# Sharing the weight low-part computation of the second block's first FFN up-projection between the Pool engine and accumulating DMAs

A Trainium2 kernel in raw Bass, reviewed for correctness before it was run.

## The reference

~~~python
import math
import jax, jax.numpy as jnp
from jax import lax
import numpy as np
D_MODEL = 1024
BATCH = 1
SEQ = 512
DEPTH = 1
CHUNK = 64
HEAD_DIM = 64
N_HEADS_FOX = 8
N_HEADS_CHUNK = 8
WIDTH_FOX = N_HEADS_FOX * HEAD_DIM
WIDTH_CHUNK = N_HEADS_CHUNK * HEAD_DIM
LEFT_CHUNKS = 8
BAND_CHUNKS = LEFT_CHUNKS + 1
REL_CLIP = 128
Q_BLOCK = 128
D_FF = 2816
CONV_WIDTH = 3
LN_EPS = 1e-5
N_MOD = 6
PROJ_SIZES = (WIDTH_FOX, WIDTH_FOX, WIDTH_FOX, N_HEADS_FOX,
              WIDTH_CHUNK, WIDTH_CHUNK, WIDTH_CHUNK, D_MODEL, D_MODEL)
PROJ_COLS = sum(PROJ_SIZES)
def _layer_norm(x, gain=None, bias=None):
    xf = x.astype(jnp.float32)
    mu = jnp.mean(xf, axis=-1, keepdims=True)
    var = jnp.mean(jnp.square(xf - mu), axis=-1, keepdims=True)
    y = (xf - mu) * lax.rsqrt(var + LN_EPS)
    if gain is not None:
        y = y * gain.astype(jnp.float32) + bias.astype(jnp.float32)
    return y.astype(x.dtype)
def _forgetting_attention(q, k, v, f_logit):
    b, s, h, dh = q.shape
    n_blk = s // Q_BLOCK
    log_f = jax.nn.log_sigmoid(f_logit.astype(jnp.float32))
    cum = jnp.cumsum(log_f, axis=1).transpose(0, 2, 1)
    scale = 1.0 / math.sqrt(dh)
    k_pos = jnp.arange(s)
    q_blocks = q.reshape(b, n_blk, Q_BLOCK, h, dh).transpose(1, 0, 2, 3, 4)
    cum_blocks = cum.reshape(b, h, n_blk, Q_BLOCK).transpose(2, 0, 1, 3)
    neg = jnp.finfo(jnp.float32).min
    def block(args):
        qb, cq, i = args
        q_pos = i * Q_BLOCK + jnp.arange(Q_BLOCK)
        logits = jnp.einsum('bqhd,bkhd->bhqk', qb, k).astype(jnp.float32) * scale
        logits = logits + cq[:, :, :, None] - cum[:, :, None, :]
        mask = k_pos[None, :] <= q_pos[:, None]
        logits = jnp.where(mask[None, None], logits, neg)
        p = jax.nn.softmax(logits, axis=-1).astype(v.dtype)
        return jnp.einsum('bhqk,bkhd->bqhd', p, v)
    out = lax.map(block, (q_blocks, cum_blocks, jnp.arange(n_blk)))
    return out.transpose(1, 0, 2, 3, 4).reshape(b, s, h * dh)
def _chunk_band_attention(q, k, v, rel_table):
    b, s, h, dh = q.shape
    n_c = s // CHUNK
    band = BAND_CHUNKS * CHUNK
    qc = q.reshape(b, n_c, CHUNK, h, dh)
    pad = ((0, 0), (LEFT_CHUNKS, 0), (0, 0), (0, 0), (0, 0))
    kp = jnp.pad(k.reshape(b, n_c, CHUNK, h, dh), pad)
    vp = jnp.pad(v.reshape(b, n_c, CHUNK, h, dh), pad)
    band_idx = jnp.arange(n_c)[:, None] + jnp.arange(BAND_CHUNKS)[None, :]
    kb = kp[:, band_idx].reshape(b, n_c, band, h, dh)
    vb = vp[:, band_idx].reshape(b, n_c, band, h, dh)
    valid = jnp.repeat(band_idx >= LEFT_CHUNKS, CHUNK, axis=1)
    q_off = LEFT_CHUNKS * CHUNK + np.arange(CHUNK)
    rel = np.clip(q_off[:, None] - np.arange(band)[None, :], -REL_CLIP, REL_CLIP) + REL_CLIP
    bias = rel_table[:, rel].astype(jnp.float32)
    scale = 1.0 / math.sqrt(dh)
    logits = jnp.einsum('bcqhd,bckhd->bchqk', qc, kb).astype(jnp.float32) * scale
    logits = logits + bias[None, None]
    logits = jnp.where(valid[None, :, None, None, :], logits, jnp.finfo(jnp.float32).min)
    p = jax.nn.softmax(logits, axis=-1).astype(v.dtype)
    out = jnp.einsum('bchqk,bckhd->bcqhd', p, vb)
    return out.reshape(b, s, h * dh)
def _causal_depthwise_conv(u, w, bias):
    s = u.shape[1]
    up = jnp.pad(u, ((0, 0), (CONV_WIDTH - 1, 0), (0, 0)))
    y = bias
    for j in range(CONV_WIDTH):
        y = y + w[j] * up[:, j:j + s]
    return y
def first_inputs(seed: int = 0) -> dict:
    key = jax.random.key(seed)
    ks = jax.random.split(key, 20)
    beta = (8.0 * DEPTH) ** -0.25
    f32 = jnp.float32
    nrm = lambda k, shape: jax.random.normal(k, shape, f32)
    col_scale = np.concatenate([
        np.ones(2 * WIDTH_FOX), beta * np.ones(WIDTH_FOX), 0.5 * np.ones(N_HEADS_FOX),
        np.ones(2 * WIDTH_CHUNK), beta * np.ones(WIDTH_CHUNK), np.ones(2 * D_MODEL)]).astype(np.float32)
    w_in = nrm(ks[2], (DEPTH, D_MODEL, PROJ_COLS)) * (D_MODEL ** -0.5) * jnp.asarray(col_scale)
    b_f = jnp.linspace(1.0, 5.0, N_HEADS_FOX, dtype=f32)[None, :] + 0.1 * nrm(ks[3], (DEPTH, N_HEADS_FOX))
    rel_bias = 0.5 * nrm(ks[4], (DEPTH, N_HEADS_CHUNK, 2 * REL_CLIP + 1))
    w_br_fox = nrm(ks[5], (DEPTH, WIDTH_FOX, D_MODEL)) * WIDTH_FOX ** -0.5
    w_br_chunk = nrm(ks[6], (DEPTH, WIDTH_CHUNK, D_MODEL)) * WIDTH_CHUNK ** -0.5
    w_out = nrm(ks[7], (DEPTH, D_MODEL, D_MODEL)) * (D_MODEL ** -0.5) * beta
    w_up = nrm(ks[8], (DEPTH, D_MODEL, 2 * D_FF)) * D_MODEL ** -0.5
    conv_w = 0.3 * nrm(ks[9], (DEPTH, CONV_WIDTH, 2 * D_FF)) + jnp.array([0.0, 0.0, 1.0], f32)[None, :, None]
    conv_b = 0.01 * nrm(ks[10], (DEPTH, 2 * D_FF))
    w_down = nrm(ks[11], (DEPTH, D_FF, D_MODEL)) * (D_FF ** -0.5) * beta
    w_ada = 0.2 * nrm(ks[12], (DEPTH, D_MODEL, N_MOD * D_MODEL)) * D_MODEL ** -0.5
    b_ada = 0.01 * nrm(ks[13], (DEPTH, N_MOD * D_MODEL))
    ln1_g = 1.0 + 0.05 * nrm(ks[14], (DEPTH, D_MODEL))
    ln1_b = 0.01 * nrm(ks[15], (DEPTH, D_MODEL))
    ln2_g = 1.0 + 0.05 * nrm(ks[16], (DEPTH, D_MODEL))
    ln2_b = 0.01 * nrm(ks[17], (DEPTH, D_MODEL))
    x = nrm(ks[0], (BATCH, SEQ, D_MODEL))
    c = nrm(ks[1], (BATCH, D_MODEL))
    return {"x": x, "c": c, "w_in": w_in, "b_f": b_f, "rel_bias": rel_bias,
            "w_br_fox": w_br_fox, "w_br_chunk": w_br_chunk, "w_out": w_out,
            "w_up": w_up, "conv_w": conv_w, "conv_b": conv_b, "w_down": w_down,
            "w_ada": w_ada, "b_ada": b_ada, "ln1_g": ln1_g, "ln1_b": ln1_b,
            "ln2_g": ln2_g, "ln2_b": ln2_b}
def first_block(x, c, w_in, b_f, rel_bias, w_br_fox, w_br_chunk, w_out, w_up, conv_w,
              conv_b, w_down, w_ada, b_ada, ln1_g, ln1_b, ln2_g, ln2_b):
    alpha = (2.0 * DEPTH) ** 0.25
    b, s, _ = x.shape
    split_points = list(np.cumsum(PROJ_SIZES)[:-1])
    cond = jax.nn.silu(c)
    for l in range(DEPTH):
        mod = cond @ w_ada[l] + b_ada[l]
        sh1, sc1, g1, sh2, sc2, g2 = jnp.split(mod[:, None, :], N_MOD, axis=-1)
        h = _layer_norm(x) * (1.0 + sc1) + sh1
        proj = h @ w_in[l]
        q_a, k_a, v_a, f_a, q_c, k_c, v_c, gate_a, gate_c = jnp.split(proj, split_points, axis=-1)
        heads_a = lambda t: t.reshape(b, s, N_HEADS_FOX, HEAD_DIM)
        heads_c = lambda t: t.reshape(b, s, N_HEADS_CHUNK, HEAD_DIM)
        o_a = _forgetting_attention(heads_a(q_a), heads_a(k_a), heads_a(v_a), f_a + b_f[l])
        o_c = _chunk_band_attention(heads_c(q_c), heads_c(k_c), heads_c(v_c), rel_bias[l])
        merged = (jax.nn.sigmoid(gate_a) * (o_a @ w_br_fox[l])
                  + jax.nn.sigmoid(gate_c) * (o_c @ w_br_chunk[l]))
        mix = merged @ w_out[l]
        x = _layer_norm(alpha * x + (1.0 + g1) * mix, ln1_g[l], ln1_b[l])
        h = _layer_norm(x) * (1.0 + sc2) + sh2
        u = _causal_depthwise_conv(h @ w_up[l], conv_w[l], conv_b[l])
        a, val = jnp.split(u, 2, axis=-1)
        y = (jax.nn.silu(a) * val) @ w_down[l]
        x = _layer_norm(alpha * x + (1.0 + g2) * y, ln2_g[l], ln2_b[l])
    return x
DEPTH_2 = 2
N_MIXERS = 2
N_META = 16
N_HEADS = 16
QK_NOPE_DIM = 64
QK_ROPE_DIM = 32
QK_HEAD_DIM = QK_NOPE_DIM + QK_ROPE_DIM
V_HEAD_DIM = 64
Q_LORA_RANK = 384
KV_LORA_RANK = 256
ROPE_THETA = 10000.0
POOL_WINDOWS = (2, 4, 8, 16)
N_POOL_GROUPS = len(POOL_WINDOWS)
POOL_GROUP_DIM = D_MODEL // N_POOL_GROUPS
NORM_EPS = 1e-6
N_MLA_LAYERS = len(range(0, DEPTH_2, N_MIXERS))
N_POOL_LAYERS = DEPTH_2 - N_MLA_LAYERS
def rmsnorm(x, g):
    xf = x.astype(jnp.float32)
    y = xf * lax.rsqrt(jnp.mean(xf * xf, axis=-1, keepdims=True) + NORM_EPS)
    return (y * g.astype(jnp.float32)).astype(x.dtype)
def rope_tables(length):
    inv = 1.0 / (ROPE_THETA ** (jnp.arange(0, QK_ROPE_DIM, 2, dtype=jnp.float32) / QK_ROPE_DIM))
    ang = jnp.arange(length, dtype=jnp.float32)[:, None] * inv[None, :]
    return jnp.cos(ang), jnp.sin(ang)
def apply_rope(x, cos, sin):
    xf = x.astype(jnp.float32)
    x1, x2 = jnp.split(xf, 2, axis=-1)
    c = cos[None, :, None, :]
    s = sin[None, :, None, :]
    return jnp.concatenate([x1 * c - x2 * s, x2 * c + x1 * s], axis=-1).astype(x.dtype)
def mla_mixer(h, w_dqkv, q_norm, w_uq, kv_norm, w_ukv, w_o, cos, sin):
    B, L, _ = h.shape
    a = h @ w_dqkv
    c_q, c_kv, k_rope = jnp.split(a, [Q_LORA_RANK, Q_LORA_RANK + KV_LORA_RANK], axis=-1)
    c_q = rmsnorm(c_q, q_norm)
    c_kv = rmsnorm(c_kv, kv_norm)
    q = (c_q @ w_uq).reshape(B, L, N_HEADS, QK_HEAD_DIM)
    q = jnp.concatenate([q[..., :QK_NOPE_DIM], apply_rope(q[..., QK_NOPE_DIM:], cos, sin)], axis=-1)
    kv = (c_kv @ w_ukv).reshape(B, L, N_HEADS, QK_NOPE_DIM + V_HEAD_DIM)
    k_nope, v = jnp.split(kv, [QK_NOPE_DIM], axis=-1)
    k_rope = apply_rope(k_rope[:, :, None, :], cos, sin)
    k = jnp.concatenate([k_nope, jnp.broadcast_to(k_rope, (B, L, N_HEADS, QK_ROPE_DIM))], axis=-1)
    scale = QK_HEAD_DIM ** -0.5
    outs = []
    for start in range(0, L, Q_BLOCK):
        end = start + Q_BLOCK
        qb = q[:, start:end]
        kb = k[:, :end]
        vb = v[:, :end]
        s = jnp.einsum('bqhd,bkhd->bhqk', qb, kb).astype(jnp.float32) * scale
        mask = jnp.arange(start, end)[:, None] >= jnp.arange(end)[None, :]
        s = jnp.where(mask[None, None], s, -jnp.inf)
        p = jax.nn.softmax(s, axis=-1).astype(vb.dtype)
        outs.append(jnp.einsum('bhqk,bkhd->bqhd', p, vb))
    o = jnp.concatenate(outs, axis=1).reshape(B, L, N_HEADS * V_HEAD_DIM)
    return o @ w_o
def pool_mixer(h, w_group, scale):
    B, L, D = h.shape
    hf = h.astype(jnp.float32).reshape(B, L, N_POOL_GROUPS, POOL_GROUP_DIM)
    csum = jnp.cumsum(hf, axis=1)
    t = jnp.arange(1, L + 1, dtype=jnp.float32)
    means = []
    for g, w in enumerate(POOL_WINDOWS):
        cg = csum[:, :, g, :]
        prev = jnp.pad(cg[:, :L - w], ((0, 0), (w, 0), (0, 0)))
        cnt = jnp.minimum(t, float(w))[None, :, None]
        means.append((cg - prev) / cnt)
    pooled = jnp.stack(means, axis=2)
    mixed = (pooled - hf).astype(h.dtype)
    y = jnp.einsum('blgc,gcd->blgd', mixed, w_group).reshape(B, L, D)
    return y * scale
def conv_ffn(h, w_up, conv_w, conv_b, w_down):
    L = h.shape[1]
    u = h @ w_up
    up = jnp.pad(u, ((0, 0), (CONV_WIDTH - 1, 0), (0, 0)))
    u = conv_b + sum(conv_w[j] * up[:, j:j + L] for j in range(CONV_WIDTH))
    gate, val = jnp.split(u, 2, axis=-1)
    return (jax.nn.silu(gate) * val) @ w_down
def second_inputs(seed: int = 0) -> dict:
    key = jax.random.key(seed)
    ks = jax.random.split(key, 24)
    f32 = jnp.float32
    def nrm(k, shape, fan_in):
        return jax.random.normal(k, shape, f32) * (fan_in ** -0.5)
    def gain(k, shape, s=0.05):
        return 1.0 + s * jax.random.normal(k, shape, f32)
    return {
        "x": jax.random.normal(ks[0], (BATCH, SEQ, D_MODEL), f32),
        "meta_tokens": jax.random.normal(ks[1], (N_META, D_MODEL), f32),
        "norm_mix_pre": gain(ks[2], (DEPTH_2, D_MODEL)),
        "norm_mix_post": gain(ks[3], (DEPTH_2, D_MODEL)),
        "norm_ffn_pre": gain(ks[4], (DEPTH_2, D_MODEL)),
        "norm_ffn_post": gain(ks[5], (DEPTH_2, D_MODEL)),
        "mla_w_dqkv": nrm(ks[6], (N_MLA_LAYERS, D_MODEL, Q_LORA_RANK + KV_LORA_RANK + QK_ROPE_DIM), D_MODEL),
        "mla_q_norm": gain(ks[7], (N_MLA_LAYERS, Q_LORA_RANK)),
        "mla_w_uq": nrm(ks[8], (N_MLA_LAYERS, Q_LORA_RANK, N_HEADS * QK_HEAD_DIM), Q_LORA_RANK),
        "mla_kv_norm": gain(ks[9], (N_MLA_LAYERS, KV_LORA_RANK)),
        "mla_w_ukv": nrm(ks[10], (N_MLA_LAYERS, KV_LORA_RANK, N_HEADS * (QK_NOPE_DIM + V_HEAD_DIM)), KV_LORA_RANK),
        "mla_w_o": nrm(ks[11], (N_MLA_LAYERS, N_HEADS * V_HEAD_DIM, D_MODEL), N_HEADS * V_HEAD_DIM),
        "pool_w_group": nrm(ks[12], (N_POOL_LAYERS, N_POOL_GROUPS, POOL_GROUP_DIM, POOL_GROUP_DIM), POOL_GROUP_DIM),
        "pool_scale": gain(ks[13], (N_POOL_LAYERS, D_MODEL), 0.1),
        "ffn_w_up": nrm(ks[14], (DEPTH_2, D_MODEL, 2 * D_FF), D_MODEL),
        "ffn_conv_w": nrm(ks[15], (DEPTH_2, CONV_WIDTH, 2 * D_FF), CONV_WIDTH),
        "ffn_conv_b": 0.01 * jax.random.normal(ks[16], (DEPTH_2, 2 * D_FF), f32),
        "ffn_w_down": nrm(ks[17], (DEPTH_2, D_FF, D_MODEL), D_FF),
    }
def second_block(x, meta_tokens, norm_mix_pre, norm_mix_post, norm_ffn_pre, norm_ffn_post,
              mla_w_dqkv, mla_q_norm, mla_w_uq, mla_kv_norm, mla_w_ukv, mla_w_o,
              pool_w_group, pool_scale, ffn_w_up, ffn_conv_w, ffn_conv_b, ffn_w_down):
    B, S, D = x.shape
    L = N_META + S
    L_pad = -(-L // Q_BLOCK) * Q_BLOCK
    meta = jnp.broadcast_to(meta_tokens.astype(x.dtype)[None], (B, N_META, D))
    h = jnp.concatenate([meta, x, jnp.zeros((B, L_pad - L, D), x.dtype)], axis=1)
    cos, sin = rope_tables(L_pad)
    for i in range(DEPTH_2):
        j = i // N_MIXERS
        a = rmsnorm(h, norm_mix_pre[i])
        if i % N_MIXERS == 0:
            m = mla_mixer(a, mla_w_dqkv[j], mla_q_norm[j], mla_w_uq[j], mla_kv_norm[j],
                          mla_w_ukv[j], mla_w_o[j], cos, sin)
        else:
            m = pool_mixer(a, pool_w_group[j], pool_scale[j])
        h = h + rmsnorm(m, norm_mix_post[i])
        f = conv_ffn(rmsnorm(h, norm_ffn_pre[i]), ffn_w_up[i], ffn_conv_w[i], ffn_conv_b[i], ffn_w_down[i])
        h = h + rmsnorm(f, norm_ffn_post[i])
    return h[:, N_META:L]
def setup_inputs(seed=0):
    out = dict(first_inputs(seed))
    for name, value in second_inputs(seed + 1).items():
        if name != "x":
            out[name + "_2"] = value
    return out
def reference(
    x, c, w_in, b_f, rel_bias, w_br_fox, w_br_chunk, w_out, w_up, conv_w, conv_b, w_down, w_ada,
    b_ada, ln1_g, ln1_b, ln2_g, ln2_b, meta_tokens_2, norm_mix_pre_2, norm_mix_post_2,
    norm_ffn_pre_2, norm_ffn_post_2, mla_w_dqkv_2, mla_q_norm_2, mla_w_uq_2, mla_kv_norm_2,
    mla_w_ukv_2, mla_w_o_2, pool_w_group_2, pool_scale_2, ffn_w_up_2, ffn_conv_w_2,
    ffn_conv_b_2, ffn_w_down_2,
):
    x = first_block(
        x, c, w_in, b_f, rel_bias, w_br_fox, w_br_chunk, w_out, w_up, conv_w, conv_b, w_down,
        w_ada, b_ada, ln1_g, ln1_b, ln2_g, ln2_b,
    )
    return second_block(
        x, meta_tokens_2, norm_mix_pre_2, norm_mix_post_2, norm_ffn_pre_2, norm_ffn_post_2,
        mla_w_dqkv_2, mla_q_norm_2, mla_w_uq_2, mla_kv_norm_2, mla_w_ukv_2, mla_w_o_2,
        pool_w_group_2, pool_scale_2, ffn_w_up_2, ffn_conv_w_2, ffn_conv_b_2, ffn_w_down_2,
    )
_drawn_inputs = setup_inputs
def setup_inputs(seed=0):
    import zlib
    import numpy as np
    out = dict(_drawn_inputs(seed))
    spreads = {}
    factors = {'rel_bias': 2.98, 'conv_b': 5.038, 'b_ada': 2.886, 'ffn_conv_b_2': 5.217}
    for name, (base, spread) in spreads.items():
        noise = np.random.default_rng([zlib.crc32(name.encode()), seed]).standard_normal(out[name].shape)
        drawn = base * np.exp(spread * noise) if base else spread * noise
        out[name] = __import__('jax').numpy.asarray(drawn.astype(out[name].dtype))
    for name, factor in factors.items():
        out[name] = (out[name] * factor).astype(out[name].dtype)
    return out
~~~

## The kernel before

This version passed the check below.

Parts that the change does not touch are left out, as marked.

~~~python
from contextlib import ExitStack
import concourse.bass as bass
from concourse import mybir
P = 128
D = 1024
KD = D // P
S1 = 512
META = 16
S2 = S1 + META
H1 = 8
H2 = 16
FF = 2816
KF = FF // P
QB = 128
RQ, RKV = 384, 256
NOPE, ROPE = 64, 32
POOLS = (2, 4, 8, 16)
ALPHA = 2.0 ** 0.25
LN_EPS, RMS_EPS = 1e-5, 1e-6
BLK = 1024
C_PAD = P - META
SHIFT = 16
RING = 4
# ... lines 24 to 26 left out
ALU = mybir.AluOpType
ACT = mybir.ActivationFunctionType
AX = mybir.AxisListType
ds = bass.ds
STAGES = [
# ... lines 32 to 36 left out
DOWN_ROWS = (1,) * (24 - KF) + (2,) * (KF - 12)
# ... lines 38 to 41 left out
NBLK = _n
NSTREAM = NBLK + RING
BATCH = {
# ... lines 45 to 52 left out
NB = {name: b for name, b, _ in STAGES}
FULL0, FREE0, _f, _u = {}, {}, 0, [0, 0, 0, 0]
TAILS = {"wo": (1, 4), "down_b": (1, 4), "pool": (0, 8), "down_c": (1, 4)}
# ... lines 56 to 59 left out
TAIL_N = {name: j for j, name in enumerate(TAILS)}
# ... lines 61 to 68 left out
FREE_END = list(_u)
# ... lines 70 to 76 left out
ATT = {"mla": (TILES2, KEYS2, S2, H2 // 2, 256)}
ORDER2 = ((0, 1, 2, 3, 4), (0, 1, 2, 4, 3))
V_PAIR = 3 * 64
V_TILE = H2 // 2 * V_PAIR
# ... lines 81 to 84 left out
V_HEAD = 64 + 1
HALF2 = 272
COL2 = 512 - HALF2
HALVES = ((0, HALF2), (HALF2, S2))
FIRST = {"up_c": META - 2, "down_c": META}
POOL_TILES = (((0, META), (META, P), (META + P, P)), ((HALF2, P), (HALF2 + P, P)))
BAND = P + 16
# ... lines 92 to 99 left out
NVEC = _v
SET_UP = 14
ADA_ORDER = (1, 0, 2, 3, 4, 5)
ADA_PE = (5, 6, 7)
ADA_DVE = KD - len(ADA_PE)
def program(nc, xT, meta, stream, ada, vecs, consts, rel, rope, yT):
    with ExitStack() as ctx:
        def sb(name, cols, dt=F32):
            return ctx.enter_context(nc.sbuf_tensor(name, [P, cols], dt))
        def region(*tensors):
            with ExitStack() as over:
                return [over.enter_context(nc.sbuf_tensor(n, [P, c], dt)) for n, c, dt in tensors]
        def sem(name):
            return ctx.enter_context(nc.semaphore(name))
        X = sb("X", KD * S2)
        w_raw = sb("w_raw", RING * BLK)
        w_hi = sb("w_hi", RING * BLK, F32R)
        w_lo = sb("w_lo", RING * BLK, F32R)
        work = sb("work", 4 * S2)
        RS = sb("RS", S2)
# ... lines 120 to 131 left out
        lnw = sb("lnw", 2 * 8 * KD + WIDE1)
        lnc = sb("lnc", 2 * 8 + 2 + 2 * KD)
        st = sb("st", 2 * 32)
        (m_out,) = region(("m_out", KD * S2, F32))
        V2, kr = region(("V2", 5 * V_TILE, F32), ("kr", S2, F32))
        (_, sqx) = region(("over_H_hi", KD * S2, F32), ("sqx", KD * S2, F32))
        H_hi = sb("H_hi", KD * S2, F32R)
        H_lo = sb("H_lo", KD * S2, F32R)
        (_, QK, XC, ada_w, ada_acc) = region(
            ("shift", SHIFT, F32), ("QK", 16 * S1, F32), ("XC", KD * S2, F32), ("ada_w", KD * D, F32),
            ("ada_acc", D, F32))
        (_, _, V_all, rel_raw, rel_hi, rel_lo, q_hi, q_lo, k_hi, k_lo, PT1, ON1, _, sel_bf, F_bf, F_tmp) = region(
            ("shift_", SHIFT, F32), ("over_QK", 16 * S1, F32), ("V_all", NQ1 * H1 * 2 * V_HEAD + 63, F32), ("rel_raw", 2 * 256, F32), ("rel_hi", 2 * 2 * 256, F32R), ("rel_lo", 2 * 2 * 256, F32R),
            ("q_hi", S1, F32R), ("q_lo", S1, F32R), ("k_hi", 2 * S1, F32R), ("k_lo", 2 * S1, F32R),
            ("PT1", 2 * 2 * S1, F32), ("ON1", 8 * P, F32), ("free_", 897, F32), ("sel_bf", 8 * P, BF16), ("F_bf", S1, BF16),
            ("F_tmp", S1, BF16))
        (O_split, mg_hi, mg_lo, gate, acc) = region(
            ("O_split", SHIFT + 16 * S1, F32R), ("mg_hi", KD * S1, F32R), ("mg_lo", KD * S1, F32R),
            ("gate", 4 * S1, F32), ("acc", 4 * S1, F32))
        mid_hi, mid_lo = region(("mid_hi", KF * S2, F32R), ("mid_lo", KF * S2, F32R))
        (Q2, K2, c_hi, c_lo, cos_t, sin_t) = region(
            ("Q2", H2 * S2, F32), ("K2", KD * S2, F32), ("c_hi", 5 * S2 + C_PAD, F32R),
            ("c_lo", 5 * S2 + C_PAD, F32R), ("cos_t", S2, F32), ("sin_t", S2, F32))
        (_, _, PT2, O2, _, q2_hi, q2_lo, k2_hi, k2_lo) = region(
            ("over_Q2", H2 * S2, F32), ("over_K2", KD * S2, F32), ("PT2", 2 * 4 * S2, F32), ("O2", S2, F32),
            ("over_c", 2560 - S2, F32), ("q2_hi", 2 * S2, F32R), ("q2_lo", 2 * S2, F32R),
            ("k2_hi", 2 * S2, F32R), ("k2_lo", 2 * S2, F32R))
        (OQ_lo, OK_hi) = region(("OQ_lo", H2 * S2 - SHIFT, F32R), ("OK_hi", SHIFT + KD * S2, F32R))
        (_, up_w_hi, up_w_lo) = region(("over_wo", (H2 + KD) * S2, F32), ("up_w_hi", RING * BLK, F32R),
                                       ("up_w_lo", RING * BLK, F32R))
        (_, up1_w_hi, up1_w_lo) = region(("shift1", SHIFT, F32), ("up1_w_hi", RING * BLK, F32R),
                                         ("up1_w_lo", RING * BLK, F32R))
        own_room = {"up_a": (up1_w_hi, up1_w_lo), "up_b": (up_w_hi, up_w_lo)}
        z_all, band_w = region(("z_all", 5 * D, F32), ("band_w", 4 * P, F32))
        (_, bands) = region(("over_mid", 2 * KF * S2, F32), ("bands", 3 * BAND, F32))
        PS = ctx.enter_context(nc.psum_tensor("PS", [P, 4, 2 * 512], F32))
        w_in = [sem(f"w_in{i}") for i in range(RING)]
        w_hi_ok, w_lo_ok = sem("w_hi_ok"), sem("w_lo_ok")
        w_used = sem("w_used")
        full = sem("full")
        free = [sem(f"free{i}") for i in range(4)]
        x_in = [sem(f"x_in{k}") for k in range(KD)]
        meta_in, vec_in = sem("meta_in"), sem("vec_in")
        cst_in, set_up, tab_in = sem("cst_in"), sem("set_up"), sem("tab_in")
        dve, act = sem("dve_step"), sem("act_step")
        ada_in = [sem(f"ada_in{i}") for i in range(KD)]
        def ada_slot(c):
            return 2 if isinstance(c, int) and c == 1 else 0
        def ada_sum(c):
            return QK[:, 0:D] if isinstance(c, int) and c == 1 else ada_acc[:, :]
        ada_used, ada_pe, ada_mm, cond_ok = sem("ada_used"), sem("ada_pe"), sem("ada_mm"), sem("cond_ok")
        shift_ok = sem("shift_ok")
        n_mean, n_xc, n_sq, n_sq_used, n_ln, n_r0, n_rs = (
            sem(s) for s in ("n_mean", "n_xc", "n_sq", "n_sq_used", "n_ln", "n_r0", "n_rs"))
        sq4_ok, sum4_ok = sem("sq4_ok"), sem("sum4_ok")
        xa_ok = sem("xa_ok")
        lnw_ok, meta_ok = sem("lnw_ok"), sem("meta_ok")
        t_ok, t_hi, h_ok = sem("t_ok"), sem("t_hi"), sem("h_ok")
        f_z, f_ln, f_ok = sem("f_z"), sem("f_ln"), sem("f_ok")
        q_ok = sem("q_ok")
        kr_ok, rope_hi, rope_lo = sem("kr_ok"), sem("rope_hi"), sem("rope_lo")
        kh_ok, kl_ok, qh_ok, ql_ok = sem("kh_ok"), sem("kl_ok"), sem("qh_ok"), sem("ql_ok")
        rel_in, rel_ok, rh_ok, rl_ok = sem("rel_in"), sem("rel_ok"), sem("rh_ok"), sem("rl_ok")
        s1_full, nmax1_ok, p1_ok = sem("s1_full"), sem("nmax1_ok"), sem("p1_ok")
        pt1_full, pt1_act, pt1_dve, pv1_done = sem("pt1_full"), sem("pt1_act"), sem("pt1_dve"), sem("pv1_done")
        inv1_ok, on1_ok, ot1_full = sem("inv1_ok"), sem("on1_ok"), sem("ot1_full")
        o1_hi, o1_lo = sem("o1_hi"), sem("o1_lo")
        stg_hi, stg_lo = sem("stg_hi"), sem("stg_lo")
        s_full, nmax_ok = sem("s_full"), sem("nmax_ok")
        p_ok = sem("p_ok")
        pt_full, pt_ok = sem("pt_full"), sem("pt_ok")
        pv_done = sem("pv_done")
        ln_ok, inv_ok, o_ok, fin_ok = sem("ln_ok"), sem("inv_ok"), sem("o_ok"), sem("fin_ok")
        pt0_ok, two_ok = sem("pt0_ok"), sem("two_ok")
        pieces_ok = sem("pieces_ok")
        o_hi, o_lo = sem("o_hi"), sem("o_lo")
        a_ok, mh_ok, ml_ok = sem("a_ok"), sem("mh_ok"), sem("ml_ok")
        y_ok, s_ok, mid_ok, midh_ok, midl_ok = (sem(s) for s in ("y_ok", "s_ok", "mid_ok", "midh_ok", "midl_ok"))
        out_done = sem("out_done")
# ... lines 211 to 296 left out
        def z_done(eng, i):
            if i == 4:
                eng.wait_ge(w_used, BLK0["pool"] + 2 + RING)
            else:
                eng.wait_ge(zt_ok, (3, 1, 2, 4)[i])
# ... lines 302 to 336 left out
        def wait_half(eng, name, s, i):
# ... lines 338 to 342 left out
            elif m < 3:
                eng.wait_ge(tail_ok[1], {"wo": 0, "down_b": 3, "down_c": 14}[name] + m + 1)
            else:
                eng.wait_ge(w_used, BLK0[name] + 2 * NB[name] + RING)
# ... lines 347 to 354 left out
        class Chain:
# ... lines 356 to 360 left out
            def wait(self, back=0):
                n = self.base + self.k - back
                self.eng.wait_ge(self.s, n if self.g is None else self.g * self.per + n)
            def turn(self, g, per):
                self.base, self.k, self.g, self.per = self.base + self.k, 0, g, per
            def end(self, turns):
                assert self.k == self.per, (self.k, self.per)
                self.base, self.k, self.g = self.base + turns * self.per, 0, None
# ... lines 369 to 413 left out
        TURNED = (slice(64, P), slice(0, 64))
        PLAIN = (slice(0, 64), slice(64, P))
# ... lines 416 to 455 left out
        def _(sp):
            for k in range(KD):
                sp.dma_start(X[:, k * S2 + META:(k + 1) * S2], xT[k]).then_inc(x_in[k], 16)
            def load_w(n, slot, at=None):
                if at is None:
                    at = n if n > BLK0["forget"] else (n + 1) % (BLK0["forget"] + 1)
                sp.wait_ge(w_lo_ok, n + 1)
                sp.dma_start(w_raw[:, slot * BLK:(slot + 1) * BLK],
                             stream[ds(at, 1)].rearrange("a p c -> p (a c)")).then_inc(w_in[slot], 16)
# ... lines 465 to 518 left out
        def _(pe):
# ... lines 520 to 533 left out
            def batch(name, bi, g, n, blocks, tiles, kks, cols, x, T, h_ready=None, between=None, place=None):
                done = 0
                for bi_, b in enumerate(blocks):
                    slot = (BLK0[name] + b) % RING
                    kk = kks[bi_] if isinstance(kks, tuple) else kks
                    pe.wait_ge(w_lo_ok, n + (b + 1 + RING))
                    for m in range(tiles):
                        if bi_ == 0:
# ... lines 542 to 736 left out
            def ada_turn(c):
# ... lines 738 to 745 left out
                else:
                    pe.wait_ge(ada_used, c * KD + (2 * ADA_DVE - KD))
                ada_rows(c, ada_sum(c), ones[:, :], not first, True).then_inc(ada_mm, 1)
            ada_turn(0)
            ada_turn(1)
# ... lines 751 to 760 left out
            with pe.Fori(0, 2) as g:
                for b in range(4):
                    slot = (BLK0["v"] + b) % RING
                    pe.wait_ge(w_lo_ok, g * 4 + (BLK0["v"] + b + 1 + RING))
                    for t in range(4):
                        if b == 0:
# ... lines 767 to 798 left out
            def w_ready(n):
                pe.wait_ge(w_lo_ok, n + 1 + RING)
            def half_block(name, b, s, rows, k0, x, start, stop, begin_tile=None, told=0, teller=None, h_wait=None,
                           cuts=None, aside=None):
# ... lines 803 to 806 left out
                for m in range(4):
                    if begin_tile is not None:
                        begin_tile(m)
                    for k in range(rows):
                        if m == 0 and h_wait is not None:
                            h_wait(k0 + k)
                        xh, xl = x(k0 + k)
# ... lines 814 to 1001 left out
            def pool_norm(s, k):
                pe.wait_ge(sqx_ok[s], TAIL_N["down_b"] * KD + k + 1)
                for i, (t0, _) in enumerate(POOL_TILES[s]):
                    o = 512 * s + i * P
# ... lines 1006 to 1009 left out
            def pool_tiles(s):
                for k in range(KD):
                    if s == 0 and k % 4 == 0:
                        pe.wait_ge(w_hi_ok, BLK0["pool"] + k // 4 + 1)
                    pe.wait_ge(xh_ok[s], TAIL_N["down_b"] * KD + k + 1)
                    for i in ((3, 4) if s else (1, 2)):
                        if s and k == 0:
# ... lines 1017 to 1033 left out
            def pool_square(s, m):
                pe.wait_ge(sqm_ok[s], TAIL0["pool"] + m + 1)
                last = pe.matmul(psum_half(0, s), ones[:, :], hf(sqx, m, s), start=m == 0, stop=m == 7)
                if m == 7:
                    last.then_inc(sum_ok[s], 1)
            def pool_half(s):
# ... lines 1040 to 1042 left out
                for m in range(8):
                    if s == 0 and m >= 2:
                        pe.wait_ge(mo_a, TAIL0["pool"] + m - 2 + 1)
                    elif s and m == 2:
                        pe.wait_ge(mo_a, TAIL0["pool"] + 8)
                    elif s and m >= 3:
                        wait_half_out(pe, "pool", 1, m - 3)
                    g, out = m // 2, pool_ps(m, s)
                    if s == 0:
# ... lines 1052 to 1094 left out
            for g in range(2):
                for b in range(4):
                    slot = (BLK0["uq"] + b) % RING
                    if g == 0 and b == 1:
                        wait_out(pe, "dqkv", 0, 3)
                        norm(2, S2, None, False, None, bank=3, square_of=lambda k: ht(K2, 2 + k, S2))
                    pe.wait_ge(w_lo_ok, g * 4 + (BLK0["uq"] + b + 1 + RING))
                    for j in range(2):
                        m = (2 * b + j) % 4
# ... lines 1104 to 1113 left out
            for b in range(2):
                slot = (BLK0["uk"] + b) % RING
                pe.wait_ge(w_lo_ok, BLK0["uk"] + b + 1 + RING)
                for m in range(4):
                    begin("uk", b, m, 0)
# ... lines 1119 to 1125 left out
            for b in range(2):
                slot = (BLK0["uv"] + b) % RING
                pe.wait_ge(w_lo_ok, BLK0["uv"] + b + 1 + RING)
                for t in range(5):
                    begin("uv", b, t, 0)
                    t0 = KEYS2[t][0]
                    for k in range(2):
                        wr = slice(slot * BLK + k * 512, slot * BLK + k * 512 + 512)
                        cs = slice((3 + k) * S2 + t0, (3 + k) * S2 + t0 + P)
                        for j, (l, r) in enumerate(((c_lo, w_hi), (c_hi, w_lo), (c_hi, w_hi))):
                            last = pe.matmul(PS[:, t % 4, 0:512], l[:, cs], r[:, wr],
                                             start=k == 0 and j == 0, stop=k == 1 and j == 2)
                    if t < 4:
                        last.then_inc(full, 1)
                last.then_inc(w_used, 1)
            for k in range(4):
                pe.wait_ge(free[k], FREE0["wo"][k] + 1)
            attention2()
            def ox2(k):
                return OK_hi[:, SHIFT + k * S2:SHIFT + (k + 1) * S2], ht(OQ_lo, 2 * k, S2)
            def ffn2(up, down, mid0):
                with pe.Fori(1, 11) as g:
                    batch(up, 0, g, g * 4 + BLK0[up], range(4), 4, 2, 4, hx(S2), S2)
                batch(down, 0, 0, BLK0[down], range(12), 4, DOWN_ROWS, 4, mid(S2), S2, (midl_ok, mid0 + 1))
                tail(down, mid(S2), DOWN_ROWS)
            def wo_place(m):
                if m in (1, 3):
                    pe.wait_ge(o_ok, 2 + 2 * H2)
            batch("wo", 0, 0, BLK0["wo"], range(4), 4, 2, 4, ox2, S2, (o_lo, 0), None, wo_place)
            tail("wo", ox2, (2,) * 4)
            sum_x_squares("wo", 0)
            sum_squares("wo", 1)
            head("up_b", "wo", 0, 0)
            head("up_b", "wo", 1, 0)
            ffn2("up_b", "down_b", KF)
            pool_tiles(0)
            pool_tiles(1)
            pool_half(0)
            pool_half(1)
            head("up_c", "pool", 0, KD)
            head("up_c", "pool", 1, KD)
            ffn2("up_c", "down_c", 2 * KF)
            sum_squares("down_c", 1)
        @block.gpsimd
        def _(gp):
            gp.sem_inc(w_lo_ok, RING)
            gp.sem_inc(fin_ok, 2)
            def lower(n, slot):
                gp.wait_ge(w_hi_ok, n + 1)
                o = slice(slot * BLK, (slot + 1) * BLK)
                gp.tensor_tensor(w_lo[:, o], w_raw[:, o], w_hi[:, o].bitcast(F32), ALU.subtract)\
                  .then_inc(w_lo_ok, 1)
            def lower_pieces(name, a=0, b=RING, told=True):
                for n in range(BLK0[name] + a, BLK0[name] + b):
                    gp.wait_ge(w_hi_ok, n + 1)
                    for j in range(4):
                        o = slice(n % RING * BLK + j * 256, n % RING * BLK + (j + 1) * 256)
                        ins = gp.tensor_tensor(w_lo[:, o], w_raw[:, o], w_hi[:, o].bitcast(F32), ALU.subtract)
                    if told:
                        ins.then_inc(w_lo_ok, 1)
                if not told:
                    ins.then_inc(pieces_ok, 1)
            def lower_ahead(name):
                hi, lo = own_room[name]
                for n in range(BLK0[name], BLK0[name] + RING):
                    gp.wait_ge(w_hi_ok, n + 1)
                    o = slice(n % RING * BLK, (n % RING + 1) * BLK)
                    gp.tensor_tensor(lo[:, o], w_raw[:, o], hi[:, o].bitcast(F32), ALU.subtract).then_inc(w_lo_ok, 1)
            def lower_blocks(a, b):
                while a % RING and a < b:
                    lower(a, a % RING)
                    a += 1
                turns = (b - a) // RING
                if turns:
                    with gp.Fori(0, turns) as g:
                        for j in range(RING):
                            lower(g * RING + (a + j), j)
                for n in range(a + turns * RING, b):
                    lower(n, n % RING)
            def lower_heads1():
                def split_q(p, i):
                    n = NQ1 * p + i
                    o = slice(i * QB, (i + 1) * QB)
                    if p:
                        gp.wait_ge(s1_full, NQ1 * (p - 1) + i + 1)
                        gp.tensor_copy(q_hi[:, o], q_raw1(p, i)).then_inc(qh_ok, 1)
                    gp.wait_ge(qh_ok, n + 1)
                    gp.tensor_tensor(q_lo[:, o], q_raw1(p, i), q_hi[:, o].bitcast(F32), ALU.subtract)\
                      .then_inc(ql_ok, 1)
                def split_k(p):
                    if p >= 2:
                        gp.wait_ge(s1_full, NQ1 * (p - 1))
# ... lines 1218 to 1241 left out
            def lower_doubled(n):
                slot = n % RING
                gp.wait_ge(w_hi_ok, n + 1)
                parts = zip(doubled(w_lo, n, slot), doubled(w_raw, n, slot), doubled(w_hi, n, slot))
                for i, ((lo, _), (_, raw), (hi, _)) in enumerate(parts):
                    ins = gp.tensor_tensor(lo, raw, hi.bitcast(F32), ALU.subtract)
                    if i == 3:
                        ins.then_inc(w_lo_ok, 1)
            def lower_qk2(p, par):
                for j, name in enumerate(("q", "k")):
# ... lines 1252 to 1257 left out
            def finish_o2(p, late):
                c = slice(256, S2) if late else slice(0, 256)
                gp.wait_ge(o_ok, part2(p, 1, late) + 2)
                if not late:
                    gp.wait_ge(o_hi, p + 1)
                gp.tensor_tensor(half2[:, c], half2[:, c], twice2[:, c], ALU.mult).then_inc(two_ok, 1)
                gp.wait_ge(two_ok, p * 2 + (late + 1))
                gp.tensor_tensor(O2[:, c], twice2[:, c], half2[:, c], ALU.subtract).then_inc(fin_ok, 1)
            def lower_o2(p):
                gp.wait_ge(o_hi, p + 2)
                gp.tensor_tensor(OQ_lo[:, ds(p * (2 * S2), S2)], O2[:, :],
                                 OK_hi[:, ds(p * S2 + SHIFT, S2)].bitcast(F32), ALU.subtract).then_inc(o_lo, 1)
            lower_blocks(0, BLK0["merge"])
            lower_heads1()
            lower_blocks(BLK0["merge"] + RING, BLK0["up_a"])
            lower_ahead("up_a")
            lower_blocks(BLK0["up_a"] + RING, BLK0["dqkv"])
            lower_pieces("dqkv")
            lower_blocks(BLK0["dqkv"] + RING, BLK0["uq"])
            for n in range(BLK0["uq"], BLK0["uk"]):
                lower_doubled(n)
            lower_blocks(BLK0["uk"], BLK0["wo"])
            gp.wait_ge(w_lo_ok, BLK0["wo"] + RING)
            for par, rows in enumerate(TURNED):
                gp.wait_ge(rope_hi, par + 1)
                gp.tensor_tensor(k2_lo[rows, par * S2:(par + 1) * S2], kr[rows, :],
                                 k2_hi[rows, par * S2:(par + 1) * S2].bitcast(F32), ALU.subtract)\
                  .then_inc(rope_lo, 1)
                gp.wait_ge(rope_lo, par + 1)
            lower_blocks(BLK0["wo"], BLK0["wo"] + 2)
            gp.wait_ge(w_lo_ok, BLK0["wo"] + 2 + RING)
            lower_qk2(0, 0)
            lower_blocks(BLK0["wo"] + 2, BLK0["wo"] + 4)
            lower_qk2(0, 1)
            lower_qk2(1, 0)
            lower_qk2(1, 1)
            with gp.Fori(1, H2 // 2 - 1) as p:
                finish_o2(p - 1, 0)
                lower_qk2(p + 1, 0)
                finish_o2(p - 1, 1)
                lower_qk2(p + 1, 1)
                lower_o2(p - 1)
            for p in (H2 // 2 - 2, H2 // 2 - 1):
                finish_o2(p, 0)
                finish_o2(p, 1)
                lower_o2(p)
            def lower_one(name, b):
                lower(BLK0[name] + b, (BLK0[name] + b) % RING)
            def add_x(name, s):
                j = TAIL_N[name]
                for k in range(KD):
                    gp.wait_ge(wm_ok[s], j * KD + k + 1)
                    x = hf(X, k, s, name)
                    gp.tensor_tensor(x, x, hf(work, k % 2, s, name), ALU.add).then_inc(xh_ok[s], 1)
            lower_blocks(BLK0["wo"] + RING, BLK0["up_b"])
            lower_ahead("up_b")
            add_x("wo", 1)
            lower_blocks(BLK0["up_b"] + RING, BLK0["pool"])
            lower_pieces("up_c", 0, 2, False)
            gp.wait_ge(pieces_ok, 1)
            gp.wait_ge(w_used, BLK0["pool"] + 2 + RING)
            gp.sem_inc(w_lo_ok, 4)
            lower_pieces("up_c", 2, 4)
            add_x("pool", 1)
            lower_blocks(BLK0["up_c"] + 4, NBLK)
        @block.scalar
        def _(act_):
            cnt_ = {"sq": 0, "xc": 0, "ln": 0, "t": 0, "four": 0}
            chain = Chain(act_, act)
            act_.sem_inc(p_ok, 2)
            def log_and_exp():
                act_.preload_act_table_set("natural_log_exp_and_others")
            def copy(out, in_, scale=1.0):
                return act_.activation(out, in_, ACT.Copy, scale=scale)
            def upper(name, b, g=0):
                n = BLK0[name] + b
                slot = n % RING
                per = NB[name]
                act_.wait_ge(w_in[slot], g * (16 * per // RING) + 16 * (n // RING + 1))
                act_.wait_ge(w_used, g * per + (n + 1))
                if isinstance(g, int) and BLK0["uq"] <= n + g * per < BLK0["uk"]:
                    for i, ((out, _), (_, raw)) in enumerate(zip(doubled(w_hi, n, slot), doubled(w_raw, n, slot))):
                        ins = copy(out, raw)
                        if i == 3:
                            ins.then_inc(w_hi_ok, 1)
                else:
                    o = slice(slot * BLK, (slot + 1) * BLK)
                    copy(w_hi[:, o], w_raw[:, o]).then_inc(w_hi_ok, 1)
            def stage(name, g=0, take=None, done=0):
                b = RING + done
                for bi, (_, end, _) in enumerate(BATCH[name]):
                    while b < end + RING:
                        upper(name, b, g)
                        b += 1
                    if take is not None:
                        take(bi)
                while b < NB[name] + RING:
                    upper(name, b, g)
                    b += 1
            def loop(name, turns, take=None, per=0):
                with act_.Fori(0, turns) as g:
                    chain.turn(g, per)
                    stage(name, g, None if take is None else lambda bi: take(g, bi))
                chain.end(turns)
            def norm(n, T, eps, src, ready, mean=False):
                if cnt_["t"]:
                    act_.wait_ge(h_ok, cnt_["t"])
                bufs = 4 if mean else 2
                for k in range(n):
                    if mean:
                        cnt_["xc"] += 1
                        act_.wait_ge(n_xc, cnt_["xc"])
                    else:
                        ready(k)
                    if k >= bufs:
                        act_.wait_ge(n_sq_used, cnt_["sq"] + 1 - bufs)
                    act_.activation(ht(work, k % bufs, T), src(k), ACT.Square).then_inc(n_sq, 1)
                    cnt_["sq"] += 1
                deviation(n, T, eps)
            def deviation(n, T, eps, bank=0, t=None):
                ln, r0 = t if t is not None else (ht(work, 2, T), ht(work, 3, T))
                act_.wait_ge(n_sq_used, cnt_["sq"])
                cnt_["ln"] += 1
                act_.activation(ln, psumT(bank, T), ACT.Ln, bias=v1("eps", eps), scale=1.0 / (n * P)).then_inc(n_ln, 1)
                act_.wait_ge(n_ln, cnt_["ln"])
                act_.activation(r0, ln, ACT.Exp, scale=-0.5).then_inc(n_r0, 1)
            def take_first(name):
                if name == "down_b":
                    act_.wait_ge(band_ok, 1)
                cnt_["four"] += 1
                def take(_):
                    for m in range(4):
                        wait_tile(act_, name, 0, m)
                        tile = full_row(m_out, m, name)
                        copy(tile, PS[:, m, COL2 + FIRST.get(name, 0):COL2 + S2]).then_inc(out_sem(name, 0, m), 1)
                        wait_out(act_, name, 0, m)
                        if m == 0:
# ... lines 1395 to 1397 left out
            def upper_ahead(before, name, i):
# ... lines 1399 to 1402 left out
                o = slice(slot * BLK, (slot + 1) * BLK)
                copy(own_room[name][0][:, o], w_raw[:, o]).then_inc(w_hi_ok, 1)
            def last_uppers(name):
                for b in range(RING, NB[name]):
# ... lines 1407 to 1409 left out
            def take_half(name, s):
                if s == 0:
                    act_.wait_ge(sum4_ok, cnt_["four"])
                for i in range(4):
                    wait_half(act_, name, s, i)
                    act_.activation(hf(work, i, s, name), psum_half(i, s, name), ACT.Square).then_inc(sqm_ok[s], 1)
                    copy(hf(m_out, i + 4, s, name), psum_half(i, s, name)).then_inc(free[i] if s else mo_a, 1)
            def root(s, c, name=None):
                act_.wait_ge(sum_ok[s], c)
# ... lines 1419 to 1427 left out
            def round_h(s, base, k):
                act_.wait_ge(th_ok[s], base + k + 1)
                copy(hf(H_hi, k, s), hf(work, k % 2, s)).then_inc(hi_ok[s], 1)
            def grow_pool(b):
                n = BLK0["pool"] + b
                slot = n % RING
                act_.wait_ge(w_in[slot], 16 * (n // RING + 1))
                for kk in range(4):
                    w = w_raw[:, slot * BLK + kk * 256:slot * BLK + (kk + 1) * 256]
                    ins = copy(w, w, v1("mix_pre", KD + 4 * b + kk))
                ins.then_inc(w_hi_ok, 1)
            def root_pool(s):
                act_.wait_ge(sum_ok[s], 4)
# ... lines 1441 to 1443 left out
            def take_z(i):
# ... lines 1445 to 1448 left out
                z_done(act_, i)
                copy(z_tile(i)[0:tn], PS[0:tn, z_psum(i), :], zroot(i)[0:tn]).then_inc(zh_ok, 1)
            def square_out(s, m):
                wait_half(act_, "pool", s, m)
                act_.activation(hf(sqx, m, s), pool_ps(m, s), ACT.Square, scale=v1("pool_scale", m))\
                    .then_inc(sqm_ok[s], 1)
            def take_out(m):
                copy(hf(m_out, m, 1), pool_ps(m, 1), v1("pool_scale", m)).then_inc(free[m % 4], 1)
            def split(n, T, hi, scale=None, shift=None):
                for k in range(n):
                    cnt_["t"] += 1
                    act_.wait_ge(t_ok, cnt_["t"])
                    if scale is not None:
# ... lines 1462 to 1464 left out
                        chain.wait()
                    copy(hi(k), ht(work, k % 2, T)).then_inc(t_hi, 1)
            def round_q1(p, i):
                copy(q_hi[:, i * QB:(i + 1) * QB], q_raw1(p, i)).then_inc(qh_ok, 1)
            def round_k1(p):
                copy(k_part1(k_hi, p), k_raw1(p)).then_inc(kh_ok, 1)
            def load_rel1(p):
                if p > FOX1:
# ... lines 1473 to 1476 left out
            def attention1():
# ... lines 1478 to 1484 left out
                def weights(n):
                    act_.wait_ge(pt1_full, 2 * n + 1)
                    if n >= 2:
                        act_.wait_ge(pv1_done, n - 1)
                    copy(pt_part1(n, 0), pt_psum1(n, 0)).then_inc(pt1_act, 1)
                def take_out(p):
                    act_.wait_ge(ot1_full, p + 1)
                    copy(o_split1(p, 0), o_turned1()).then_inc(o1_hi, 1)
                for n in range(STEPS1):
                    p, i = divmod(n, NQ1)
# ... lines 1495 to 1504 left out
            def stage_head(p, par, j):
                name = ("q", "k")[j]
                copy(head_part(name, par, 1), head_raw(name, p, par)).then_inc(stg_hi, 1)
            def attention2():
                pairs, U = H2 // 2, 10
# ... lines 1510 to 1523 left out
                def round_o(p):
                    act_.wait_ge(fin_ok, p * 2 + 4)
                    copy(OK_hi[:, ds(p * S2 + SHIFT, S2)], O2[:, :]).then_inc(o_hi, 1)
                def weights(p, t, first):
                    par = t // 5
                    act_.wait_ge(pt_full, p * U + (t + 3))
                    if not first:
                        act_.wait_ge(pv_done, part2(p, par, 0, 2))
                    copy(pt2(par, 0, 0, QB), PS[:, 2, 512 * (t % 2):512 * (t % 2) + QB]).then_inc(pt0_ok, 1)
                def step(p, t, first, last):
                    par, pos = divmod(t, 5)
# ... lines 1535 to 1589 left out
            def grow_x():
                for k in range(KD):
                    copy(x1(k), x1(k), ALPHA).then_inc(xa_ok, 1)
            def squares1(l, s, ks=range(KD)):
                for k in ks:
# ... lines 1595 to 1607 left out
            def take_row1(l, s, i):
                act_.wait_ge(row1_ok, value1(l, s, i))
                to = {2: h1(RS, 0, s), 3: gate[:, s * HALF1:(s + 1) * HALF1], 4: h1(work, 3, s)}[i]
                copy(to, spread1(i, s)).then_inc(rc1_ok, 1)
            def affine1(s, k):
                act_.wait_ge(z1_ok, tile1(1, s, k))
# ... lines 1614 to 1618 left out
            def round1(l, s, k):
                act_.wait_ge(t1_ok, tile1(l, s, k))
                w = h1(work, k % 2, s)
                if l == 0:
                    chain.done(act_.activation(w, w, ACT.Identity, bias=mod[:, 24 + k:25 + k], scale=modp[:, 32 + k:33 + k]))
                    chain.wait()
                copy(h1(H_hi, k, s), w).then_inc(hi1_ok, 1)
            def norm1(name):
                l = NORMS1[name]
# ... lines 1628 to 1696 left out
            def take_merge(g, bi):
                for m in range(4):
# ... lines 1699 to 1706 left out
                    if bi == 3:
                        act_.wait_ge(a_ok, g * 4 + (4 + m + 1))
                        copy(mg_hi[:, ds((g * 4 + m) * S1, S1)], acc[:, m * S1:(m + 1) * S1]).then_inc(mh_ok, 1)
            loop("merge", 2, take_merge)
            log_and_exp()
# ... lines 1712 to 1720 left out
            def behind_up():
# ... lines 1722 to 1725 left out
                act_.wait_ge(meta_ok, 5 + KD)
                copy(metas(H_hi), RS[:, 256:256 + KD * META].rearrange("p (k t) -> p k t", k=KD)).then_inc(meta_ok, 1)
            ffn("up_a", "down_a", S1, 0, 0, behind_first, behind_up)
            act_.wait_ge(meta_ok, 15)
# ... lines 1730 to 1757 left out
            def take_uqs(g, bi):
                take_uq(g, bi, 0)
                if (g, bi) == (0, 1):
                    for k in range(2):
                        cnt_["t"] += 1
                        act_.wait_ge(t_ok, cnt_["t"])
                        copy(ht(c_hi, 3 + k, S2), ht(K2, 2 + k, S2)).then_inc(t_hi, 1)
                take_uq(g, bi, 1)
                if (g, bi) == (0, 0):
# ... lines 1767 to 1769 left out
            def take_uk(bi):
                for m in range(4):
                    wait_tile(act_, "uk", bi, m)
                    copy(ht(K2, 4 * bi + m, S2), psum2(m)).then_inc(out_sem("uk", bi, m), 1)
                if bi == 0:
                    for par, rows in enumerate(TURNED):
                        act_.wait_ge(kr_ok, 2 * par + 2)
                        copy(k2_hi[rows, par * S2:(par + 1) * S2], kr[rows, :]).then_inc(rope_hi, 1)
            stage("uk", 0, take_uk)
            wait_out(act_, "uq", 0, 0)
# ... lines 1780 to 1847 left out
        def _(v):
# ... lines 1849 to 1855 left out
            v.sem_inc(ml_ok, 4)
            def loop(turns, per, body):
                with v.Fori(0, turns) as g:
                    chain.turn(g, per)
# ... lines 1860 to 2477 left out
            def take_out(m):
                v.wait_ge(sqm_ok[0], TAIL0["pool"] + m + 1)
                v.tensor_scalar(hf(m_out, m, 0), pool_ps(m, 0), v1("pool_scale", m), None, ALU.mult).then_inc(mo_a, 1)
            def take_dqkv(bi, m, dst):
# ... lines 2482 to 2658 left out
def kernel(**inputs):
# ... lines 2660 to 2684 left out
    args = {n: nc.dram_tensor(n, a.shape, mybir.dt.from_np(a.dtype), kind="ExternalInput").ap()
            for n, a in arrays.items()}
    yT = nc.dram_tensor("yT", (KD, P, S1), F32, kind="ExternalOutput").ap()
# ... lines 2688 to 2691 left out
~~~

## The change

In the steady turns of `up_b`, the low part of each weight block (`w_raw - w_hi`) is no longer computed by Pool alone. For odd ring slots, ACT writes the negated rounded weight into `w_lo`, and an accumulating DMA issued from Pool adds `w_raw`, leaving the same difference. Even slots keep the Pool subtraction. Pool reports a DMA-made block on `w_lo_ok` only after the DMA has landed, so the waits in SP and PE stay as they are.

~~~diff
--- before.py
+++ after.py
@@ -167,8 +167,9 @@
         PS = ctx.enter_context(nc.psum_tensor("PS", [P, 4, 2 * 512], F32))
         w_in = [sem(f"w_in{i}") for i in range(RING)]
         w_hi_ok, w_lo_ok = sem("w_hi_ok"), sem("w_lo_ok")
         w_used = sem("w_used")
+        lo_in, neg_seen = sem("lo_in"), sem("neg_seen")
         full = sem("full")
         free = [sem(f"free{i}") for i in range(4)]
         x_in = [sem(f"x_in{k}") for k in range(KD)]
         meta_in, vec_in = sem("meta_in"), sem("vec_in")
@@ -1174,8 +1175,30 @@
                 gp.wait_ge(w_hi_ok, n + 1)
                 o = slice(slot * BLK, (slot + 1) * BLK)
                 gp.tensor_tensor(w_lo[:, o], w_raw[:, o], w_hi[:, o].bitcast(F32), ALU.subtract)\
                   .then_inc(w_lo_ok, 1)
+            def lower_by_dma(n, slot, turn):
+                gp.wait_ge(w_hi_ok, n + 1)
+                gp.sem_inc(neg_seen, 1)
+                o = slice(slot * BLK, (slot + 1) * BLK)
+                gp.dma_start(w_lo[:, o].bitcast(F32), w_raw[:, o], accum_op=ALU.add).then_inc(lo_in, 16)
+                gp.wait_ge(lo_in, turn)
+                gp.wait_ge(w_lo_ok, n + RING)
+                gp.sem_inc(w_lo_ok, 1)
+            def lower_both(a, b):
+                while a < BLK0["up_b"] + 2 * RING or a % RING:
+                    lower(a, a % RING)
+                    a += 1
+                turns = (b - a) // RING
+                with gp.Fori(0, turns) as g:
+                    for j in range(RING):
+                        n = g * RING + (a + j)
+                        if j % 2:
+                            lower_by_dma(n, j, g * 32 + (16 * (j // 2) + 16))
+                        else:
+                            lower(n, j)
+                for n in range(a + turns * RING, b):
+                    lower(n, n % RING)
             def lower_pieces(name, a=0, b=RING, told=True):
                 for n in range(BLK0[name] + a, BLK0[name] + b):
                     gp.wait_ge(w_hi_ok, n + 1)
                     for j in range(4):
@@ -1311,9 +1334,10 @@
                     gp.tensor_tensor(x, x, hf(work, k % 2, s, name), ALU.add).then_inc(xh_ok[s], 1)
             lower_blocks(BLK0["wo"] + RING, BLK0["up_b"])
             lower_ahead("up_b")
             add_x("wo", 1)
-            lower_blocks(BLK0["up_b"] + RING, BLK0["pool"])
+            lower_both(BLK0["up_b"] + RING, BLK0["down_b"])
+            lower_blocks(BLK0["down_b"], BLK0["pool"])
             lower_pieces("up_c", 0, 2, False)
             gp.wait_ge(pieces_ok, 1)
             gp.wait_ge(w_used, BLK0["pool"] + 2 + RING)
             gp.sem_inc(w_lo_ok, 4)
@@ -1341,9 +1365,13 @@
                         if i == 3:
                             ins.then_inc(w_hi_ok, 1)
                 else:
                     o = slice(slot * BLK, (slot + 1) * BLK)
-                    copy(w_hi[:, o], w_raw[:, o]).then_inc(w_hi_ok, 1)
+                    if name == "up_b" and slot % 2 and not isinstance(g, int):
+                        copy(w_hi[:, o], w_raw[:, o])
+                        copy(w_lo[:, o], w_raw[:, o], -1.0).then_inc(w_hi_ok, 1)
+                    else:
+                        copy(w_hi[:, o], w_raw[:, o]).then_inc(w_hi_ok, 1)
             def stage(name, g=0, take=None, done=0):
                 b = RING + done
                 for bi, (_, end, _) in enumerate(BATCH[name]):
                     while b < end + RING:
~~~

## The check

The check is the build for the chip, then a run in the instruction-level simulator with its race detector on. The run must end, and the outputs must be finite and agree with the reference within bounds. The ways it can end:

A. it passes
B. a data race: two accesses to the same memory (SBUF, PSUM or DRAM) that nothing orders, a PSUM bank conflict among them
C. a semaphore race: a wait that different increments can meet, or an increment or clear that is not ordered with a wait and can change what the wait sees
D. deadlock or hang: instructions wait on each other for ever, whether the build finds the cycle, the simulator stops, or the run times out
E. NaN or inf turns up in an output or on the way
F. wrong values: finite, but they differ from the reference by more than the check allows
G. a read of memory that was never written or still holds another tile's data, or an access out of bounds
H. the build refuses the kernel: no space, an operand or instruction that the hardware rules do not allow, or a check of the builder such as low-precision accumulation
I. the chip stops the program with an error

## The review, before the run

**Which blocks take the new path.** The two engines must agree.
- PE runs group 0 of `up_b` in `head`, then `pe.Fori(1, 11)` with four blocks per group, so `up_b` has 44 blocks. Write U for `BLK0["up_b"]`.
- ACT's `stage` works RING ahead. Group 0 with integer g prepares U+4..U+7. A loop over g=1..10 prepares U+8..U+47. The new branch needs `not isinstance(g, int)`.
- `lower_both` uses plain `lower` below `BLK0["up_b"] + 2 * RING`. U is not a multiple of RING, so plain `lower` also takes U+8, and the loop makes 8 turns over U+9..U+40, with DMA in slots 1 and 3.
- ACT's set covers Pool's if ACT's loop starts at group 1. Its call is not shown.
- The final ACT trip also writes negated data into odd slots for the first four `down_b` blocks. Plain `lower` overwrites them after `w_hi_ok`, so this is wasted work only.

**`w_lo` ownership.**
- ACT waits for `w_used >= n+1`. With the offset of RING, this means PE has finished block n-4, including its `w_lo` reads.
- ACT's second copy carries the `w_hi_ok` increment. The unmarked first copy precedes it on an in-order engine, as in the `doubled` path and `grow_pool`.
- Pool waits for `w_hi_ok >= n+1` before the DMA reads and writes `w_lo`. The earlier write to this slot reaches ACT through `w_lo_ok`, PE and `w_used`. No unordered pair was found.

**`w_raw` reuse.** SP's `load_w` waits for `w_lo_ok >= n+1` before refilling a slot. That count moves only after `gp.wait_ge(lo_in, turn)`, so the DMA source is stable.

**`lo_in`.**
- Turn g waits for 32g+16 at j=1 and 32g+32 at j=3. Two DMAs add 32 per turn, and the last wait is 256 after 16 DMAs.
- Each wait precedes the next DMA, so completions never mix. The Trainium skill's "DMA: Bandwidth & Descriptors" warns of that mixing when two in-flight DMAs share a semaphore.

**`w_lo_ok`.**
- After blocks 0..n-1 it stands at n+RING. `gp.wait_ge(w_lo_ok, n + RING)` therefore makes the preceding subtraction's increment land before `gp.sem_inc(w_lo_ok, 1)`.
- The next subtraction follows in Pool's program order. Each value has one producer, and PE's threshold `b + 1 + RING` is unchanged.

**`neg_seen`.** It is incremented and never awaited. It can satisfy no wait and block nobody.

**Progress.** ACT gains a copy but no wait. Pool waits only for its DMA and its own earlier work. No new cycle exists.

**Numerics.** Scale -1 before the same F32R rounding gives -`w_hi`, assuming rounding symmetric in sign. Adding `w_raw` gives the residual. The Pool path also rounds that residual on its F32R output and the DMA does not. That is a tiny difference in an already small term. ACT initialises the whole destination slice first.

**Instruction rules.**
- The same skill page ties accumulating DMA to the Pool queue, and this one is issued there.
- Both sides are `[128, 1024]` float32 with contiguous 4 KiB rows. Offsets are static and no dtype cast is asked for. Each destination element is named once.

**Least trust.** The weakest place is `w_lo[:, o].bitcast(F32)` as a DMA destination. PE later consumes this tensor as F32R, and every other visible producer of it writes F32R. A builder that insists on a rounded producer for each such operand would refuse this DMA. The shown material neither states nor excludes that rule. Also unseen are the constructor's room for Pool DMA descriptors in a tightly packed SBUF, and the semaphore total, which grows by two. The simulator-side ordering is sound, so refusal at build is the main alternative to a pass.

Chances: A 0.53, B 0.06, C 0.05, D 0.03, E 0.01, F 0.06, G 0.01, H 0.23, I 0.02.

Forecast: A

## The result

The version passed the check. It also gave the right result on a Trainium2 chip.

## An earlier try

An earlier version of this change failed with a semaphore race:

~~~text
SemaphoreRace: Pool (I-10409) increments semaphore 105:w_lo_ok from 165 to 166 and is not ordered after SP (I-15797)'s wait for it >= 163, which can be met by Pool (I-10384) (incremented it to 163) and also by this update: on hardware the wait may pass after either.
~~~

From that version to this one:

~~~diff
--- before.py
+++ after.py
@@ -162,19 +162,19 @@
         (_, up1_w_hi, up1_w_lo) = region(("shift1", SHIFT, F32), ("up1_w_hi", RING * BLK, F32R),
                                          ("up1_w_lo", RING * BLK, F32R))
         own_room = {"up_a": (up1_w_hi, up1_w_lo), "up_b": (up_w_hi, up_w_lo)}
         z_all, band_w = region(("z_all", 5 * D, F32), ("band_w", 4 * P, F32))
         (_, bands) = region(("over_mid", 2 * KF * S2, F32), ("bands", 3 * BAND, F32))
         PS = ctx.enter_context(nc.psum_tensor("PS", [P, 4, 2 * 512], F32))
         w_in = [sem(f"w_in{i}") for i in range(RING)]
         w_hi_ok, w_lo_ok = sem("w_hi_ok"), sem("w_lo_ok")
         w_used = sem("w_used")
-        lo_in = sem("lo_in")
+        lo_in, neg_seen = sem("lo_in"), sem("neg_seen")
         full = sem("full")
         free = [sem(f"free{i}") for i in range(4)]
         x_in = [sem(f"x_in{k}") for k in range(KD)]
         meta_in, vec_in = sem("meta_in"), sem("vec_in")
         cst_in, set_up, tab_in = sem("cst_in"), sem("set_up"), sem("tab_in")
         dve, act = sem("dve_step"), sem("act_step")
         ada_in = [sem(f"ada_in{i}") for i in range(KD)]
         def ada_slot(c):
             return 2 if isinstance(c, int) and c == 1 else 0
@@ -1172,32 +1172,34 @@
             gp.sem_inc(w_lo_ok, RING)
             gp.sem_inc(fin_ok, 2)
             def lower(n, slot):
                 gp.wait_ge(w_hi_ok, n + 1)
                 o = slice(slot * BLK, (slot + 1) * BLK)
                 gp.tensor_tensor(w_lo[:, o], w_raw[:, o], w_hi[:, o].bitcast(F32), ALU.subtract)\
                   .then_inc(w_lo_ok, 1)
             def lower_by_dma(n, slot, turn):
                 gp.wait_ge(w_hi_ok, n + 1)
+                gp.sem_inc(neg_seen, 1)
                 o = slice(slot * BLK, (slot + 1) * BLK)
                 gp.dma_start(w_lo[:, o].bitcast(F32), w_raw[:, o], accum_op=ALU.add).then_inc(lo_in, 16)
-                gp.wait_ge(lo_in, 16 * turn)
+                gp.wait_ge(lo_in, turn)
+                gp.wait_ge(w_lo_ok, n + RING)
                 gp.sem_inc(w_lo_ok, 1)
             def lower_both(a, b):
                 while a < BLK0["up_b"] + 2 * RING or a % RING:
                     lower(a, a % RING)
                     a += 1
                 turns = (b - a) // RING
                 with gp.Fori(0, turns) as g:
                     for j in range(RING):
                         n = g * RING + (a + j)
                         if j % 2:
-                            lower_by_dma(n, j, g * 2 + (j // 2 + 1))
+                            lower_by_dma(n, j, g * 32 + (16 * (j // 2) + 16))
                         else:
                             lower(n, j)
                 for n in range(a + turns * RING, b):
                     lower(n, n % RING)
             def lower_pieces(name, a=0, b=RING, told=True):
                 for n in range(BLK0[name] + a, BLK0[name] + b):
                     gp.wait_ge(w_hi_ok, n + 1)
                     for j in range(4):
                         o = slice(n % RING * BLK + j * 256, n % RING * BLK + (j + 1) * 256)
~~~

## Which parts matter

Each of these was run through the same check:

- the change without its part at lines 1345 to 1345 (from `copy(w_hi[:, o], w_raw[:, o]).then_inc(w_hi_ok, 1)`) of the kernel before: gave wrong values ("output 0 (1, 512, 1024): relative error 6.212e-01 (under 2e-2 is asked for); farthest at (0, 391, 682): -5.296119213104248 for 1.6793675422668457")

## Why

**Increment order on `w_lo_ok`.** This is the riskiest place, and the earlier try decides it. A plain `lower` attaches its increment to the subtraction. `lower_by_dma` raises the same semaphore with a separate `gp.sem_inc(w_lo_ok, 1)`. The Trainium skill's PSUM page says the sequencer waits for earlier engine instructions only to be dispatched, so a standalone increment does not prove they completed.

The earlier message can be decoded from the counts. After block n the semaphore stands at n + 1 + RING, so 163 belongs to block 158 (slot 2) and 166 to block 161 (slot 1). The slots fit a subtraction and a DMA block. The SP wait for 163 is `load_w` with n = 162, which refills slot 2. Had block 158's subtraction still been running, a later block's separate increment could have supplied 163. SP would then have overwritten `w_raw` under a live read.

The present code has `gp.wait_ge(w_lo_ok, n + RING)` before the increment. At n = 161 Pool waits for 165, so every earlier increment has landed first. The next subtraction is issued only after the `sem_inc`. The values therefore arrive in block order.

**DMA completion.** `gp.wait_ge(lo_in, turn)` stands before the increment. Trip g waits for 32g+16 and 32g+32, and each wait precedes the next DMA. Eight trips make 16 DMAs and a last value of 256. The earlier form, `16 * turn` with `g * 2 + (j // 2 + 1)`, gives the same numbers, so that rewrite changed no threshold.

**The seed.** The DMA adds to what `w_lo` already holds. `copy(w_lo[:, o], w_raw[:, o], -1.0).then_inc(w_hi_ok, 1)` supplies the negated rounded weight, and Pool waits for `w_hi_ok` at n + 1. The run without this ACT part gave a relative error of 0.62. The fit is plain: `w_lo` then receives `w_raw` plus the slot's old contents, so the low part carries at least a whole weight, and the sum of several after further trips. That run also shows that the DMA path really feeds the result.

**Matching block sets.** With 44 blocks in `up_b` and U = `BLK0["up_b"]` not on a multiple of RING, Pool's loop covers U+9..U+40. ACT's looped branch covers U+8..U+47 if it starts at group 1. ACT must seed at least what Pool accumulates. Extra seeds at the end are harmless, because plain `lower` overwrites `w_lo`. A missed seed would give the kind of error that the left-out run shows. The passing values support that the seeds cover Pool's set, though the ACT loop call is left out above.

**Buffer reuse.** ACT's `act_.wait_ge(w_used, g * per + (n + 1))` puts its write into `w_lo` behind PE's reads of the slot's previous block. SP refills `w_raw` only after `w_lo_ok`, hence after the DMA has landed.

**Build.** The bitcast of an F32R tensor to F32 as an accumulating destination was accepted, and PE's reads of it gave right values.

**Not settled.** Two things were added together after the earlier try: `gp.sem_inc(neg_seen, 1)` and the wait on `w_lo_ok`. No run shown here has only one of them. The lack of that wait explains the reported race by itself. No wait on `neg_seen` appears in the code shown, and whether the checker or the DMA needs that instruction after the `w_hi_ok` wait is not run.

## On a chip

A simulator pass is one schedule with the race detector on. It does not by itself show how an accumulating DMA behaves beside other writes on silicon, where the Trainium skill's DMA page says nothing holds the destination bytes between its read and its write. In the code, ACT's seed comes before the DMA through `w_hi_ok` and PE's reads come after it through `w_lo_ok`, and the reported run on a Trainium2 chip was right.

## The review in hindsight

The forecast was right, and the step that decided it was the right one: "makes the preceding subtraction's increment land before `gp.sem_inc(w_lo_ok, 1)`." The earlier try failed without that wait, with a semaphore race on exactly this count. The per-turn `lo_in` thresholds also held.

One small weakness: `neg_seen` was closed with "It can satisfy no wait and block nobody". That shows it is harmless, but leaves open why an instruction stands between the `w_hi_ok` wait and the DMA. The evidence does not answer that either.

The main doubt, the bitcast destination with 0.23 on a build refusal, was stated openly as resting on an unseen rule. The build raised no objection.

## What to carry to other kernels

When a producer that signals by an engine-attached increment is partly replaced by one that signals with a standalone `sem_inc`, check that a wait or an explicit drain puts the standalone one behind every earlier increment of that semaphore. Otherwise a consumer's wait can be met by the wrong producer, as the earlier try showed. When a subtraction becomes an accumulating DMA, list the blocks that are seeded and the blocks that are accumulated, and make sure the first list covers the second. The run without the seed ended with finite but badly wrong values.
